# A change to a kernel

A Trainium2 kernel in Tile. Each change is traced through the code before it is run; then its result is given, and at the end why.

## The inputs

From the reference program:

~~~python
D_MODEL = 1024
BATCH = 1
SEQ = 1024
DEPTH = 2
N_MIXERS = 2
CONV_WIDTH = 3
HEAD_DIM = 64
N_Q_HEADS = D_MODEL // HEAD_DIM
N_KV_HEADS = 4
GROUP = N_Q_HEADS // N_KV_HEADS
WINDOW = 128
BLOCK = 128
D_FF = ((8 * D_MODEL // 3 + 255) // 256) * 256
QKV_WIDTH = (N_Q_HEADS + 2 * N_KV_HEADS) * HEAD_DIM
N_CONV_LAYERS = (DEPTH + 1) // 2
N_ATTN_LAYERS = DEPTH // 2
EPS = 1e-6
kernel_name = "hybrid_shortconv_swa_sink_alibi_swiglu"
_drawn_inputs = setup_inputs
def setup_inputs(seed: int = 0) -> dict:
    key = jax.random.key(seed)
    ks = jax.random.split(key, 14)
    f32 = jnp.float32
    d = D_MODEL
    def w(k, shape, fan_in):
        return jax.random.normal(k, shape, f32) * (fan_in ** -0.5)
    return {
        "x": jax.random.normal(ks[0], (BATCH, SEQ, d), f32),
        "conv_w_in": w(ks[1], (N_CONV_LAYERS, d, 3 * d), d),
        "conv_w": w(ks[2], (N_CONV_LAYERS, CONV_WIDTH, d), CONV_WIDTH),
        "conv_w_out": w(ks[3], (N_CONV_LAYERS, d, d), d),
        "attn_w_qkv": w(ks[4], (N_ATTN_LAYERS, d, QKV_WIDTH), d),
        "attn_q_gain": 1.0 + 0.05 * jax.random.normal(ks[5], (N_ATTN_LAYERS, HEAD_DIM), f32),
        "attn_k_gain": 1.0 + 0.05 * jax.random.normal(ks[6], (N_ATTN_LAYERS, HEAD_DIM), f32),
        "attn_sinks": 0.5 * jax.random.normal(ks[7], (N_ATTN_LAYERS, N_Q_HEADS), f32),
        "attn_w_o": w(ks[8], (N_ATTN_LAYERS, N_Q_HEADS * HEAD_DIM, d), N_Q_HEADS * HEAD_DIM),
        "norm_mixer": 1.0 + 0.05 * jax.random.normal(ks[9], (DEPTH, d), f32),
        "norm_ffn": 1.0 + 0.05 * jax.random.normal(ks[10], (DEPTH, d), f32),
        "ffn_w_gate_up": w(ks[11], (DEPTH, d, 2 * D_FF), d),
        "ffn_w_down": w(ks[12], (DEPTH, D_FF, d), D_FF),
    }
def setup_inputs(seed=0):
    import zlib
    import numpy as np
    out = dict(_drawn_inputs(seed))
    spreads = {}
    factors = {'attn_q_gain': 6.288, 'attn_k_gain': 6.275, 'attn_sinks': 200.0}
    for name, (base, spread) in spreads.items():
        noise = np.random.default_rng([zlib.crc32(name.encode()), seed]).standard_normal(out[name].shape)
        drawn = base * np.exp(spread * noise) if base else spread * noise
        out[name] = __import__('jax').numpy.asarray(drawn.astype(out[name].dtype))
    for name, factor in factors.items():
        out[name] = (out[name] * factor).astype(out[name].dtype)
    return out
~~~

## The kernel

This version passes the check below. Parts that the changes do not touch are left out, as marked.

~~~python
import heapq
from collections import deque
from contextlib import ExitStack
from types import SimpleNamespace
import concourse.bass as bass
import concourse.tile as tile
from concourse import mybir
from concourse._compat import with_exitstack
F32 = mybir.dt.float32
F32R = mybir.dt.float32r
AF = mybir.ActivationFunctionType
ALU = mybir.AluOpType
P = 128
D = 1024
T = 1024
NK = D // P
NB = T // P
HD = 64
NH = 16
DFF = 2816
NF = DFF // P
# ... lines 22 to 36 left out
C_ID = C_HALF + 2
C_DIST = C_ID + P
SUB = P // 2
KEYS = 3 * SUB
C_END = C_DIST + KEYS
LAG = 6
QUERY_ORDER = (0, 5, 2, 6, 1, 3, 4)
# ... lines 44 to 50 stand in the diff
KINDS = 7
SUMS = {2: 3, 3: 0, 5: 2, 6: 1}
GROUP = 4
HALF = T // 2
RING = 8
PAIRS = NF // 2
SLOTS = (PAIRS + 1) // 2
# ... lines 58 to 60 left out
def trunk_kernel(ctx: ExitStack, tc: tile.TileContext, xT, small, w_in, w_out, w_q, w_v, w_o, w_gu, w_dn, out):
    nc = tc.nc
    sb = ctx.enter_context(tc.tile_pool(name="sb", bufs=1))
# ... lines 64 to 66 left out
    def slot(tag, shape=(P, D), dtype=F32, bufs=1):
        uid[0] += 1
        return sb.tile(list(shape), dtype, tag=tag, name=f"{tag}_{uid[0]}", bufs=bufs)
    def pair_slot(tag):
        return slot(tag, (P, 2, D), F32R)
    def bank(tag):
        uid[0] += 1
        return pm.tile([P, 512], F32, tag=tag, name=f"{tag}_{uid[0]}", bufs=4 if tag == "acc" else 1)
    def plain(ap):
        return ap.bitcast(F32)
    class Weights:
# ... lines 78 to 87 left out
        def load(self, src, k0, n):
            c = slice(k0 * P, (k0 + n) * P)
            nc.sync.dma_start(self.raw[:, c].rearrange("p (k c) -> p k c", c=P), src)
        def load_pairs(self, src, k0, n):
            c = slice(k0 * P, (k0 + n) * P)
            p = slice(k0 // 2 * P, (k0 + n + 1) // 2 * P)
# ... lines 94 to 97 left out
        def split(self, k0, n, hi_eng, lo_eng):
            c = slice(k0 * P, (k0 + n) * P)
            if self.hi is None:
                self.alloc()
            if hi_eng is act:
                act.copy(self.hi[:, c], self.raw[:, c])
            else:
                hi_eng.tensor_copy(self.hi[:, c], self.raw[:, c])
            lo_eng.tensor_tensor(self.lo[:, c], self.raw[:, c], plain(self.hi)[:, c], ALU.subtract)
    def load_w(src, n, hi_eng=act, lo_eng=dve):
# ... lines 108 to 111 left out
    SPARE = ("P0", "P1")
    class Acc:
        def __init__(self, tags=("acc", "acc")):
            self.parts = [(bank(tags[h]), slice(h * 512, h * 512 + 512)) for h in (0, 1)]
        def half(self, h):
            return self.parts[h][0]
    def product_step(ps, w, xs, k, first, last):
        wh = w.hi[:, k * P : (k + 1) * P]
        wl = w.lo[:, k * P : (k + 1) * P]
        for j in (0, 1):
            for h in (0, 1):
                c = slice(h * 512, h * 512 + 512)
                pe.matmul(ps.half(h), wh, xs[:, j, c], start=first and j == 0, stop=False)
            yield
        for h in (0, 1):
            c = slice(h * 512, h * 512 + 512)
            pe.matmul(ps.half(h), wl, xs[:, 0, c], start=False, stop=last)
        yield
    def product(ps, w, operands, n=None):
# ... lines 131 to 136 left out
    def times(out_t, ps, in1):
        for src, c in ps.parts:
# ... lines 139 to 144 left out
        slot(tag, bufs=2)
# ... lines 146 to 149 left out
    X = [slot(f"X{k}") for k in range(NK)]
# ... lines 151 to 155 left out
    def finish_x(stage, m, first, hi_eng=act, ss_eng=pool, parts=1):
# ... lines 157 to 161 left out
        cs = [slice(i * D // parts, (i + 1) * D // parts) for i in range(parts)]
        for c in cs:
            if hi_eng is act:
# ... lines 165 to 167 left out
        for c in cs:
            dve.scalar_tensor_tensor(xs[:, 1, c], X[m][:, c], g, plain(xs[:, 0, c]), ALU.mult, ALU.subtract)
        if first:
            state["ss"] = slot("G1")
            act.activation(state["ss"], X[m], AF.Square)
        else:
            sq = slot(("G2", "G11")[m % 2])
# ... lines 175 to 184 left out
    def token_r():
        r = slot("r", (P, NB))
        m = slot("rs_m", (P, NB))
        for h in range(2):
            c = slice(h * 4, h * 4 + 4)
# ... lines 190 to 194 left out
        ps = bank("P3")
# ... lines 196 to 203 left out
        hi, lo = slot("G3", dtype=F32R), slot("G4", dtype=F32R)
# ... lines 205 to 220 left out
        for src, c in ps.parts:
# ... lines 222 to 224 left out
        ps = Acc()
# ... lines 226 to 230 left out
    def conv_layer(follow):
# ... lines 232 to 246 left out
        ps = bank("P3")
# ... lines 248 to 276 left out
        line = Line()
        at = line.at
        line.end = -2 * 18 * MM
# ... lines 280 to 282 left out
        rows = [None, None]
# ... lines 284 to 299 left out
        for u in (0, 2):
            dst = [out_sums[i, u : u + 2][:, :, 0 : 4 * P] for i in range(4)]
            parts = [[w_out[2 * (u + i) + r][:, c] for i in (0, 1)] for r in (0, 1) for c in (0, 1)]
# ... lines 303 to 335 left out
        def keep(name, ps, tag, t):
            it = {}
            def copy(i):
                if not it:
                    it["x"] = slot(tag)
                act.copy(it["x"][:, halves[i]], ps.half(i))
# ... lines 342 to 351 left out
        def part(p, odd, h):
            return lambda: X[2 * p + odd][:, halves[h]]
        def t2(p):
            def get():
                if p // 2 not in T2:
                    T2[p // 2] = slot("WL", (P, 2, HALF), bufs=2)
                return T2[p // 2][:, p % 2]
# ... lines 359 to 552 left out
        back("b0", "G10", t + 40.0)
# ... lines 554 to 557 left out
        back("c1", "G11", t + 48.0)
        at(t + 58.5, gate_back, 1, "c1")
        back("c0", "G10", t + 60.0)
        at(t + 70.5, gate_back, 0, "c0")
        Z, put_z = operands_of(
            line,
            {
                0: ("A0", "A1"),
# ... lines 566 to 568 left out
                4: ("A0", "A1"),
# ... lines 570 to 588 left out
        def lead_in(done):
            s = line.end
            def add_by_dma(to, of):
                nc.gpsimd.dma_start(to(), of(), accum_op=ALU.add)
# ... lines 593 to 600 left out
            for p in range(4):
# ... lines 602 to 609 left out
                if p < 3:
                    t_1, t_c, t_2, t_3, t_4 = ((-4.4, 0.2, 1.6, 3.6, 8.2), (-3.5, 1.2, 2.6, 4.5, 9.2), (-2.6, 7.6, 9.4, 5.4, 15.0))[p]
                    at(s + t_1, add_by_dma, b11, b12)
                    at(s + t_c, lambda t2=t2, b22=b22: act.copy(t2(), b22()))
# ... lines 614 to 660 left out
        channel_mixer(
# ... lines 662 to 672 left out
            slots=(
                ("XS0", "XS1"),
                ("XS2", "XS3"),
                ("XS4", "XS5"),
                ("A0", "A1"),
                ("XS6", "XS7"),
                ("A2", "A3"),
                ("A4", "A5"),
            ),
        )
# ... lines 683 to 689 stand in the diff
    lo_half, hi_half = slice(0, HALF), slice(HALF, T)
    class Line:
        def __init__(self):
            self.end = 0.0
            self.parts = []
            self.heap = []
            self.n = 0
        def at(self, t, f, *args):
            self.n += 1
            heapq.heappush(self.heap, (t, self.n, f, args))
        def work(self, n, f, *args):
            self.parts.append((self.end, f, args))
# ... lines 702 to 706 left out
        def run(self):
            for t, f, args in self.parts:
# ... lines 709 to 725 left out
    def added_sums(dst, parts, line, t, gap):
        def copy(i):
            if isinstance(parts[i], list):
                for j, part in enumerate(parts[i]):
                    nc.sync.dma_start(dst[i][j], part)
            else:
                nc.sync.dma_start(dst[i], parts[i])
        def add(to, of):
            nc.gpsimd.dma_start(dst[to], dst[of], accum_op=ALU.add)
        for i in range(4):
            line.at(t + 0.5 * gap * i, copy, i)
        for i, (to, of) in enumerate(((0, 2), (2, 3), (3, 0), (1, 3))):
            line.at(t + gap * (2.5 + i), add, to, of)
    def first_added_sums(layer, line, t, gap):
        tile_ = first_sums[layer]
        for u in (0, 2):
            dst = [tile_[i, u : u + 2][:, :, 0 : 4 * P] for i in range(4)]
            parts = [w_gu[layer, r * NF + u : r * NF + u + 2][:, :, c] for r, c in ((0, 0), (0, 1), (1, 0), (1, 1))]
            added_sums(dst, parts, line, t + 0.5 * u * gap, gap)
    def load_pair(it, tag, w1, w2):
        it["raw"] = slot(tag, (P, 2, 2, 4 * P))
        for i, w in enumerate((w1, w2)):
# ... lines 748 to 760 left out
    def split_steps(out_hi, out_lo, raw, lo_eng=dve):
        return (
            lambda: act.copy(out_hi, raw),
            lambda: lo_eng.tensor_tensor(out_lo, raw, plain(out_hi), ALU.subtract),
        )
    def split_steps_of_minus(out_hi, out_lo, raw, lo_eng=dve):
        return (
            lambda: act.activation(out_hi, raw, AF.Copy, scale=-1.0),
            lambda: lo_eng.scalar_tensor_tensor(out_lo, raw, -1.0, plain(out_hi), ALU.mult, ALU.subtract),
        )
    def scheme(line, ring_tags, before=None):
        at = line.at
# ... lines 773 to 805 left out
        def granule_work(it, n, ops_of, j, bank_of, start, stop):
            for e in range(n):
                def three(e=e):
# ... lines 809 to 811 left out
                    c = slice(e * P, (e + 1) * P)
# ... lines 813 to 817 left out
        def ring_granule(n, ops_of, j, bank_of, start, stop, src=None, raw_of=None, room=None, split=True, lo_eng=dve, lead=LEAD):
            it = {}
            t = line.end
            if src is not None:
# ... lines 822 to 826 left out
            if split and room is None:
                at(line.end, lambda: ring.append(it["tag"]))
            return it
        def bank_at(u, name, tag):
            def get():
                if (u, name) not in units:
                    units[u, name] = bank(tag)
                return units[u, name]
# ... lines 835 to 849 left out
        def put(k, p, src, t, lo_eng=dve, minus=False):
# ... lines 851 to 861 left out
    def channel_mixer(layer, next_stage, src_of, operands, raw_tags, extra_tags, keep_tags, slots, begin_with=(), first_w=None, line=None, lead_in=None, before=None, follow=None):
        line = line or Line()
        at = line.at
# ... lines 865 to 979 left out
            dve.scalar_tensor_tensor(X[m][:, c], X[m][:, c], g, units["rows", h], ALU.mult, ALU.mult)
# ... lines 981 to 1287 left out
        for m in range(GROUP):
            dst = [down_sums[layer][m][i][:, 0 : PAIRS * P] for i in range(4)]
            parts = [w_dn[layer, 2 * m + r][:, c] for r in (0, 1) for c in (0, 1)]
            added_sums(dst, parts, line, steady_begins + 75.0 * m, 9.0)
        if layer == 0:
            first_added_sums(1, line, begin + 10.0, 18.0)
            for i, (u, n) in enumerate(((0, 2), (2, 2), (KEYS_AS_PAIR, 1))):
                dst = [q_sums[s, u : u + n][:, :, 0 : 4 * P] for s in range(4)]
                parts = [w_q[e, u : u + n][:, :, r] for e in (0, 1) for r in (0, 1)]
# ... lines 1297 to 1336 left out
        for k in range(1, KINDS):
            if k == KINDS - 1 and next_stage is not None:
                t = line.end
                for i, (m, h) in enumerate([(m, 0) for m in range(NK)] + [(m, 1) for m in range(1, NK, 2)]):
# ... lines 1341 to 1349 left out
    def after_silu(op):
        issue_behind(op, state["silu"], "of use to the attention layer only")
    def attention_layer():
        line = yield
        at = line.at
# ... lines 1355 to 1359 left out
        def constants():
            dve.tensor_scalar(sinks, sinks, -1.0, None, ALU.mult)
            dve.scalar_tensor_tensor(qkg, qkg, 1.0 / HD**0.5, cst[:, C_KG : C_KG + 1], ALU.mult, ALU.mult)
# ... lines 1363 to 1367 left out
        def head_mean(st):
            m = slot("hr_m", (P, NB, 2), bufs=2)
            dve.scalar_tensor_tensor(
                m,
                st[:, 0 : 2 * NB].rearrange("p (b h) -> p b h", h=2),
                1.0 / HD,
                it["eps"].unsqueeze(2).to_broadcast([P, NB, 2]),
# ... lines 1375 to 1378 left out
        def head_log(m):
            y = slot("hr_y", (P, NB, 2), bufs=3)
            act.activation(y, m, AF.Ln)
            return y
        def head_guess(y, inv):
            act.activation(y, y, AF.Exp, scale=-0.5)
            t = slot("hr_t", (P, NB, 2), bufs=2)
            dve.tensor_tensor(t, y, y, ALU.mult)
            if inv is not None:
                dve.tensor_tensor(y, y, inv.unsqueeze(1).to_broadcast([P, NB, 2]), ALU.mult)
# ... lines 1389 to 1396 left out
        def operand_sums(p, tags, t):
# ... lines 1398 to 1401 left out
            def first():
                if len(tags) == 2:
                    s["tiles"] = [slot(tag, (P, 2, 2, HALF), F32R) for tag in tags]
                    s["t"] = [a[:, i] for a in s["tiles"] for i in (0, 1)]
# ... lines 1406 to 1414 left out
            def sum_(i):
                raw = s["raw"]
                of, g, less = (
# ... lines 1418 to 1422 left out
                dve.scalar_tensor_tensor(raw[i], of, g, less, ALU.mult, ALU.subtract)
            def hi(i):
                act.copy(s["t"][i][:, 0], s["raw"][i])
            def lo(i):
                dve.tensor_tensor(s["t"][i][:, 1], s["raw"][i], plain(s["t"][i][:, 0]), ALU.subtract)
            def store_one(i):
                nc.gpsimd.dma_start(q_ops[p, i], plain(s["t"][i]).rearrange("p j c -> p (j c)"))
            def store(i):
                dst = q_ops[p, 2 * i : 2 * i + 2].rearrange("k p c -> p k c")
                nc.gpsimd.dma_start(dst, plain(s["tiles"][i]).rearrange("p k j c -> p k (j c)"))
            at(t, first)
            for n, i in enumerate((0, 2, 1, 3)):
# ... lines 1435 to 1439 left out
        def project_v(q):
            ps = []
            for i in range(4):
                if i % 2 == 0:
                    pb = bank("acc")
                ps.append(pb[:, (i % 2) * 256 : (i % 2) * 256 + 256])
                t = slice((4 * q + i) * P, (4 * q + i + 1) * P)
                for k in range(NK):
                    wh, wl = it["wv"][k // 4]
                    c = slice((k % 4) * 256, (k % 4) * 256 + 256)
# ... lines 1450 to 1453 left out
        def keep_v(q, pair):
            if pair == 0:
                v.append(slot(f"A{4 + q}", (P, 4, NKV, 2, HD), F32R))
            two = []
            for i in (2 * pair, 2 * pair + 1):
                src = it["v", q][i].rearrange("p (g d) -> p g d", d=HD)
# ... lines 1460 to 1463 left out
            for hi, lo, src, rb in two:
                dve.scalar_tensor_tensor(lo, src, rb, plain(hi), ALU.mult, ALU.subtract)
        kz = {}
        def spread(eng, wide, y):
            copy = act.copy if eng is act else eng.tensor_copy
            copy(wide.rearrange("p (b h d) -> p b h d", b=4, h=2), y.unsqueeze(3).to_broadcast([P, 4, 2, HD]))
        def turn_blocks(pb, wide):
            for b in range(4):
                t = slice(b * P, (b + 1) * P)
                pe.transpose(pb[:, t], wide[:, t], ident)
        def scale_rows(raw, wide, q, pb):
            turn_blocks(pb, wide)
            c = slice(q * 512, q * 512 + 512)
            dve.tensor_tensor(raw[:, c], raw[:, c], pb, ALU.mult)
        s_bufs = []
        def score_buffers():
            g2 = slot("G2")
            s_bufs.append(slot("s0", (P, 2 * KEYS)))
# ... lines 1482 to 1489 stand in the diff
            def load(name, src, n, t):
                def f():
                    it[name] = Weights()
                    nc.sync.dma_start(it[name].raw.rearrange("p (k c) -> p k c", k=n), src)
                at(t, f)
            def split_v(q):
                raw = it["wv", q].raw
                hi, lo = (slot(f"G{8 + 2 * i + q}", dtype=F32R) for i in (0, 1))
                dve.tensor_copy(hi, raw)
                dve.tensor_tensor(lo, raw, plain(hi), ALU.subtract)
                it.setdefault("wv", []).append((hi, lo))
            t = begin
# ... lines 1502 to 1508 stand in the diff
            operand_sums(0, ("A2", "A3"), t - 4.6)
            operand_sums(1, ("A0", "A1"), t + 1.5)
            operand_sums(2, ("A4", "A5"), t + 8.0)
            def mean():
                ps = bank("P3")
                for b in range(NB):
                    c = slice(b % 4 * P, (b % 4 + 1) * P)
                    pe.matmul(ps[:, b : b + 1], state["ss", b // 4][:, c], ones, start=True, stop=True)
                it["ps"] = ps
            def token_rows():
                m = slot("rs_m", (P, NB))
                it["r"], it["eps"] = slot("r", (P, NB)), slot("eps_r", (P, NB))
                dve.tensor_scalar(m, it["ps"][:, 0:NB], 1.0 / D, EPS, ALU.mult, ALU.add)
                dve.tensor_scalar(it["eps"], m, EPS, None, ALU.mult)
                rsqrt(it["r"], m, (P, NB))
            def part(g, e, i):
# ... lines 1525 to 1528 left out
                rows, rest = (slice(x * HD, (x + 1) * HD) for x in (e, 1 - e))
                if i == 0:
                    act.copy(hi[rows, e, :], raw[rows, :])
                elif i == 1:
                    dve.tensor_copy(hi[rest, e, :], raw[rows, :])
                elif i == 2:
                    eng = dve if (g, e) == (0, 0) else pool
                    eng.tensor_tensor(lo[rows, e, :], raw[rows, :], plain(hi[rows, e, :]), ALU.subtract)
                else:
                    act.copy(lo[rest, e, :], plain(lo[rows, e, :]))
            it["part"] = part
# ... lines 1540 to 1547 left out
            operand_sums(3, ("G8", "G10", "G9", "G11"), line.end + 0.1)
            first_pairs()
        Q = {}
        O = {}
# ... lines 1552 to 1555 left out
        parts = {}
        PV = {}
# ... lines 1558 to 1564 left out
        def pair_rooms():
# ... lines 1566 to 1570 left out
            g0 = slot("G0", (P, 2, 4 * P))
            rooms["raws"] = [x[:, i] for x in (wr, g0) for i in (0, 1)]
            rooms["grans"] = wl + [rooms["spare"], slot("G2", (P, 2, 4 * P), F32R)]
            rooms["banks"] = [bank(f"P{i}") for i in range(3)]
# ... lines 1575 to 1578 left out
        def load_granule(j):
# ... lines 1580 to 1584 left out
            elif j == len(seq):
                nc.sync.dma_start(raw_room(j).rearrange("p (k c) -> p k c", c=P), w_o[0][:, 0 : len(early), :])
        def split_granule(j, hi_eng=dve, lo_eng=pool):
            g, raw = gran_room(j), raw_room(j)
            act.copy(g[:, 0], raw) if hi_eng is act else hi_eng.tensor_copy(g[:, 0], raw)
            lo_eng.tensor_tensor(g[:, 1], raw, plain(g[:, 0]), ALU.subtract)
# ... lines 1591 to 1593 left out
        def raw_of_even(u):
            name = "key" if u == KEYS_AS_PAIR else "query"
            if name not in even_raw:
                even_raw[name] = slot("G1" if u == KEYS_AS_PAIR else "G7")
# ... lines 1598 to 1600 left out
        def raw_of_odd(u):
            if u == KEYS_AS_PAIR:
                if 1 not in key_raw:
                    key_raw[1] = slot("X6")
# ... lines 1605 to 1607 left out
            if not last_raw:
                both = slot("XS7", (P, 2, D))
                last_raw[0] = both[:, 0], both[:, 1]
            return last_raw[0]
        def finish(u, k, soon):
# ... lines 1613 to 1616 left out
            if k == 0:
                soon(lambda: act.copy(held(1), ps()))
            if k == 5:
                soon(lambda: act.activation(held(0), ps(), AF.Copy, scale=-1.0))
            if k == 2:
                soon(lambda: act.copy(even(1), ps()))
# ... lines 1623 to 1633 left out
        def three(j, p, x):
            u, k = seq[j]
            ps, g = bank_of(u, k), gran_room(j)
            c = slice(p * P, (p + 1) * P)
            begin, end = k in (0, 1, 4, 5) and p == 0, p == NK // 2 - 1
            for i, (w, b) in enumerate(((0, 0), (0, 1), (1, 0))):
                pe.matmul(ps, g[:, w, c], x[:, b, :], start=begin and i == 0, stop=end and i == 2, skip_group_check=True)
                yield
        def first_pairs():
# ... lines 1643 to 1645 left out
            def squares(g, h):
                if h == 0:
                    s["side", g] = slot(f"G{5 + g}")
                c = halves_of[h]
                act.activation(s["side", g][:, c], key_raw[g][:, c], AF.Square)
            def stats(g):
                s["st", g] = bank("P3")
                head_stats(s["st", g], s["side", g], 0, NB)
# ... lines 1654 to 1660 left out
            def wide(g, q):
                spread(act, s["side", g][:, halves_of[q]], s["y", g][:, 4 * q : 4 * q + 4, :])
            def rows(g, q):
                s["rows"] = bank("P3")
                turn_blocks(s["rows"], s["side", g][:, halves_of[q]])
            def scale(g, q):
                raw = key_raw[g][:, halves_of[q]]
                dve.scalar_tensor_tensor(raw, raw, qkg, s["rows"], ALU.mult, ALU.mult)
# ... lines 1669 to 1675 left out
            def stats_work(g):
# ... lines 1677 to 1681 left out
                for q in (0, 1):
                    at(t + 2.4 + 0.6 * q, wide, g, q)
# ... lines 1684 to 1687 left out
            for j in range(n_first):
# ... lines 1689 to 1715 left out
                if j == 9:
                    for i, d in enumerate((0.7, 0.06, 1.6, 3.1)):
                        at(t + d, it["part"], 0, 0, i)
# ... lines 1719 to 1739 left out
            pos["free"] = "P3"
# ... lines 1741 to 1747 left out
            for d, f in ((0, first.rows1), (1, first.hi2), (1.5, first.hi3), (2, first.lo2), (3, first.lo3)):
                agenda.setdefault(d, []).append(f)
        def q_tag(i, h):
            crossed = ("G5", "G4") if i // 2 % 2 == 0 else ("G4", "G5")
            return ("G3", crossed[0])[h] if i % 2 == 0 else (crossed[1], "G6")[h]
        def keep_q(i, raw_of, side=None, later=0, steps=False):
            t = {}
# ... lines 1755 to 1761 stand in the diff
                if "st" not in t:
                    t["st"] = bank(pos["free"])
                for b in range(b0, b0 + n, 2):
                    head_stats(t["st"], t["side"][b // 4][:, b % 4 * P : (b % 4 + 2) * P], b, 2)
            def mean():
                t["m"] = head_mean(t["st"])
                t["y"] = head_log(t["m"])
# ... lines 1769 to 1772 left out
            def halves(e):
                rows = [slice(0, HD), slice(HD, P)]
                return rows[e], rows[1 - e]
            def raw_half(h, rows):
                return t["raw"][rows, h * 512 : h * 512 + 512].rearrange("p (s q) -> p s q", q=SUB)
            def part_hi(h, e):
                rows, _ = halves(e)
                if e == 0:
                    Q.setdefault(i, []).append(slot(q_tag(i, h), (P, 8, 2, SUB), F32R))
                act.copy(Q[i][h][rows, :, e, :], raw_half(h, rows))
            def part_lo(h, e, eng=pool):
                rows, rest = halves(e)
                q = Q[i][h]
                eng.tensor_tensor(q[rest, :, e, :], raw_half(h, rows), plain(q)[rows, :, e, :], ALU.subtract)
            rows_of = lambda h: scale_rows(t["raw"], t["side"][h], h, bank(pos["free"]))
            wide_of = lambda h: spread(pool, t["side"][h], t["y"][:, 4 * h : 4 * h + 4, :])
            if steps:
                shared = lambda h: spread(act, t["side"][h], t["y"][:, 4 * h : 4 * h + 4, :])
# ... lines 1791 to 1827 left out
            ):
                for f in fs:
                    plan(d + later, f)
        def key_blocks(b):
            return [1] if b == 0 else [0, 1]
        def sub_keys(b, sub):
            s = 2 * b + sub
            k0 = max(s - 2, 0) * SUB
            return k0, (s + 1) * SUB - k0
        def scores(i, b):
            hi, lo = kz[i // 4]
            g = i // 2 % 2
            ps = bank("P0").rearrange("p (e c) -> p e c", e=2)
            for sub in (0, 1):
                k0, n = sub_keys(b, sub)
                kc = slice(k0, k0 + n)
                q = Q[i][b // 4][:, (2 * b + sub) % 8].rearrange("p e q -> p (e q)")
                pe.matmul(ps[:, sub, 0:n], q, hi[:, g, kc], start=True, stop=False)
                pe.matmul(ps[:, sub, 0:n], q, lo[:, g, kc], start=False, stop=True)
            S[i, b] = {"ps": ps}
        def maxima(i, b):
# ... lines 1849 to 1853 left out
            for sub in (0, 1):
                _, n = sub_keys(b, sub)
                end = (1 + sub) * KEYS
                live = s[:, end - n : end]
                mx = least[i // 2, b // 4][:, (2 * b + sub) % 8, i % 2 : i % 2 + 1]
                dve.tensor_tensor_reduce(
                    live,
                    u["ps"][:, sub, 0:n],
# ... lines 1862 to 1870 left out
        def exponents(i, b):
# ... lines 1872 to 1874 left out
            for sub in (0, 1):
                live = u["live"][sub]
                den = sums[i // 2, b // 4][:, (2 * b + sub) % 8, i % 2 : i % 2 + 1]
                act.activation(live, live, AF.Exp, bias=u["mx"][sub], scale=-1.0, accum_out=den)
        def turn(i, b):
            u = S.pop((i, b))
            own, pos["free"] = ("P1", "P3") if i % 2 else ("P3", "P1")
            ps = bank(own)
            for blk in range(b == 0, 3):
                c = slice(blk * P, (blk + 1) * P)
# ... lines 1885 to 1893 stand in the diff
                parts[p, b] = [slot(part_tag(p, b, l), (P, 3, 2, P), F32R) for l in (0, 1)]
            f = int(b == 0)
            act.copy(parts[p, b][0][:, f:, e, :], PT[i, b][:, f:3])
        def turn_lo(i, b):
            p, e = i // 2, i % 2
            f = int(b == 0)
# ... lines 1900 to 1919 stand in the diff
                        O[p, h] = slot(f"G{8 + 2 * p + h}", (P, 2, HALF))
                else:
# ... lines 1922 to 1935 stand in the diff
                t = least[p, h]
                tiles = sinks[:, 2 * p : 2 * p + 2]
                pool.tensor_tensor(t, t, tiles.unsqueeze(1).to_broadcast([P, 8, 2]), ALU.subtract)
                act.activation(t, t, AF.Exp)
                pool.tensor_tensor(sums[p, h], sums[p, h], t, ALU.add)
            def wide():
                d = sums[p, h]
                if k == 0:
                    dve.reciprocal(d, d)
                it["wide"] = slot("s1", (P, HALF))
                spread(pool, it["wide"], d[:, 4 * k : 4 * k + 4, :])
            def rows():
                it["ps"] = bank(pos["free"])
                turn_blocks(it["ps"], it["wide"])
            def scale():
                c = slice(k * 2 * P, (k + 1) * 2 * P)
                o = O[p, h][:, :, c].rearrange("p e (s q) -> p s e q", q=SUB)
                dve.tensor_tensor(o, o, it["ps"].rearrange("p (s e q) -> p s e q", s=4, q=SUB), ALU.mult)
            return wide, rows, scale, sink
        due = {}
        divisions = {}
        for p in range(NK // 2):
            for h in (0, 1):
                for k in (0, 1):
                    *steps, sink = divide_steps(p, h, k)
                    divisions[p, h, k] = wide, rows, scale = steps
# ... lines 1962 to 1964 left out
                    due.setdefault(n - 2, []).append(wide)
                    due.setdefault(n, []).extend([rows, scale])
        for n in due:
            due[n].sort(key=lambda f: f.__name__ == "wide")
        units = [(2 * p + e, b) for p in range(NK // 2) for b in range(NB) for e in range(2)]
        NU = len(units)
        pos = {"n": -LAG, "step": 0, "free": "P1", "piece": 0, "values": None}
        agenda = {}
        def plan(d, f):
            agenda.setdefault(pos["step"] + d, []).append(f)
        def planned_early():
            for f in agenda.pop(pos["step"] - 0.5, []):
                f()
        def planned():
            for f in agenda.pop(pos["step"], []):
                f()
            pos["step"] += 1
        def step(work, full=True):
            n = pos["n"]
            pos["n"] += full
            at = lambda d, f: f(*units[n - d]) if full and 0 <= n - d < NU else None
            def value(d, sub):
                if full and 0 <= n - d < NU and (n - d) % 2 == 0:
                    i, b = units[n - d]
                    values(i // 2, b, sub)
            def rest(d, e):
                if (n - d) % 2 == e:
                    at(d, keep_o)
            pos["piece"] = 0
            def piece():
                next(work, None)
                pos["piece"] += 1
# ... lines 1997 to 2006 stand in the diff
                "H": lambda: at(2, turn_hi),
                "L": lambda: at(2, turn_lo),
                "P": piece,
                "k": planned_early,
                "K": planned,
            }
            for c in ORDER:
                calls[c]()
        o_split = {}
        def split_o(i, tag, d):
            o_split[i] = pair_slot(tag)
            for h in (0, 1):
                hi, lo = split_o_half(i, h, pool)
                plan(d + h, hi)
                plan(d + h + 0.5, lo)
        def split_o_half(i, h, lo_eng):
            hi, lo = (o_split[i][:, j, h * HALF : h * HALF + HALF] for j in (0, 1))
            raw = lambda: O[i // 2, h][:, i % 2, :]
            return (
                lambda: act.copy(hi, raw()),
                lambda: lo_eng.tensor_tensor(lo, raw(), plain(hi), ALU.subtract),
# ... lines 2028 to 2030 left out
        def soon(f):
            plan(-0.5 if pos["piece"] == 0 else 0, f)
# ... lines 2033 to 2035 left out
        def room(n):
            if n >= 4 and n < 8:
                if n not in first_rooms:
                    first_rooms[n] = slot(("G8", "G10", "G11", "G9")[n - 4], (P, 2, HALF), F32R)
# ... lines 2040 to 2042 left out
        def load_operand(n):
            if n < len(loads):
                k, p = loads[n]
                src = q_ops[p, STREAMED.index(k)].rearrange("p (j c) -> p j c", c=HALF)
                nc.sync.dma_start(plain(room(n)), src)
        def after_use(n):
            if n < 4:
                load_operand(n + 8)
            elif n == 4:
                load_operand(12)
            elif n >= 8:
                load_operand(n + 5)
        def work_of_pairs():
            n = 0
            for j in range(n_first, len(seq)):
                u, k = seq[j]
                plan(0, lambda j=j: split_granule(j + 1, dve, pool) if j > n_first else None)
                if j > n_first:
                    load_granule(j + 2)
                for p in range(NK // 2):
# ... lines 2063 to 2065 left out
                    for i in range(3):
# ... lines 2067 to 2071 left out
                        if i == 2 and p == NK // 2 - 1:
# ... lines 2073 to 2075 left out
                            if k == 4:
                                raw, side = raw_of_odd(u)
                                keep_q(2 * u + 1, lambda raw=raw: raw, side, later=-0.5)
                        if n % 7 in (2, 4, 5, 0):
                            yield
        keys_and_values()
        yield
        E = mybir.EngineType
        with tc.manual_schedule(engines={E.PE, E.Activation, E.DVE, E.Pool, E.SP}):
            rooms["banks"] = [bank("acc") for _ in range(4)]
# ... lines 2086 to 2094 stand in the diff
                for i, n in ((0, 34), (1, 37), (2, 39), (3, 41)):
                    if pos["n"] == n:
                        split_o(i, ("A0", "XS1", "XS3", "XS5")[i], 0)
                step(work)
            run(work)
            pos["values"] = None
            j = len(seq)
            w = SimpleNamespace(hi=gran_room(j)[:, 0], lo=gran_room(j)[:, 1])
            todo = [late[0], late[1]]
            free = ["XS4", "XS7"]
            first_w = {}
            for m in range(NK):
                acc = Acc()
                work = product(acc, w, o_split, len(early))
                for k in range(len(early)):
# ... lines 2110 to 2117 stand in the diff
                        for t, tag in ((NK - 2, "XS0"), (NK - 1, "XS2")):
                            o_split[t] = pair_slot(tag)
                            for i, f in enumerate(split_o_half(t, 0, dve)):
                                plan(0.5 + i, f)
                        both = slot("WR", (P, 2, len(late) * P), bufs=2)
                        for t, tag in enumerate(("WH", "WL")):
                            raw = both[:, t]
                            nc.sync.dma_start(raw.rearrange("p (k c) -> p k c", c=P), w_o[t][:, len(early) :, :])
                            first_w[t] = {"w": slot(tag, (P, 2, len(late) * P), F32R, bufs=2)}
                            for i, f in enumerate(split_steps(first_w[t]["w"][:, 0], first_w[t]["w"][:, 1], raw)):
                                plan(1 + t + 0.5 * i, f)
                    step(work, full=(k != REST or m in (1, 2, 4, 5, 6)) and pos["n"] < NU + 5)
# ... lines 2130 to 2132 left out
                plan(0, lambda m=m, acc=acc: add_x(m, acc))
                w = w_next
            assert pos["n"] == NU + 5 and not todo
# ... lines 2136 to 2139 left out
        for e in (0, 1):
            wide, rows, scale = divisions[NK // 2 - 1, 1, e]
            hi, lo = split_o_half(NK - 2 + e, 1, dve)
            begin_with += [(0.0 + 2.7 * e, wide), (2.6 + 2.5 * e, rows), (2.6 + 2.5 * e, scale), (6.5 + 1.2 * e, hi), (7.5 + 1.2 * e, lo)]
        channel_mixer(
# ... lines 2145 to 2152 left out
            keep_tags=("WH", "WL", "A1", "A3", "A4"),
            slots=(
# ... lines 2155 to 2160 left out
                ("A2", "A1"),
# ... lines 2162 to 2177 left out
def _small(inp):
    import numpy as np
    f = np.float32
    def cols(v):
        return v.reshape(-1, P).T
    c = np.zeros((P, C_END), f)
    gains = [inp["norm_mixer"][0], inp["norm_ffn"][0], inp["norm_mixer"][1], inp["norm_ffn"][1]]
    for s, g in enumerate(gains):
# ... lines 2186 to 2188 left out
    c[:, C_SINK : C_SINK + NK] = np.repeat(inp["attn_sinks"][0][HEADS].reshape(NK, 2).T, SUB, axis=0)
# ... lines 2190 to 2193 left out
    c[:, C_NEGS : C_NEGS + NK] = np.repeat((-slopes).astype(f).reshape(NK, 2).T, SUB, axis=0)
    c[:, C_ONES] = 1.0
    c[:HD, C_HALF] = 1.0
    c[HD:, C_HALF + 1] = 1.0
    c[:, C_ID : C_ID + P] = np.eye(P, dtype=f)
    d = np.arange(P)[:, None] % SUB + P - np.arange(KEYS)[None, :]
    c[:, C_DIST : C_DIST + KEYS] = np.where((d >= 0) & (d < P), -d.astype(f), f(MASKED))
    return c
def _layout(inp):
    import numpy as np
    qkv = inp["attn_w_qkv"][0]
    rows = np.arange(NH * HD).reshape(NH, HD)
    q_cols = rows[HEADS].reshape(-1)
    o_rows = rows[HEADS].reshape(NK // 2, 2, 2, HD).transpose(0, 2, 1, 3).reshape(-1)
    qk = np.concatenate([qkv[:, q_cols], qkv[:, NH * HD : NH * HD + 256]], axis=1)
    wv = qkv[:, NH * HD + 256 :]
    return {
        "xT": np.ascontiguousarray(inp["x"][0].T),
# ... lines 2212 to 2214 left out
        "w_q": _pair_tiles(qk).reshape(NK // 2 + 1, 2, P, 2, 4 * P).swapaxes(0, 1).copy(),
# ... lines 2216 to 2221 left out
def kernel(**inputs):
# ... lines 2223 to 2231 left out
    args.append(nc.dram_tensor("out_0", (D, T), F32, kind="ExternalOutput").ap())
# ... lines 2233 to 2235 left out
    return np.ascontiguousarray(r.results[0]["out_0"].T)[None]
~~~

## The check

Each version is built for the chip and then run in the instruction-level simulator with its race detector on. The run must end, and the outputs must be finite and agree with the reference within bounds. A version can fail by a data race, a semaphore race, a deadlock, NaN or inf, wrong values, a read of memory that it has not written, or a refusal by the build. The simulator fills memory that was never written with NaN and refuses most reads of bytes that still belong to an earlier tile. Tile gives a tile its slot at its first write; tiles of one tag take their slots in the order in which the code first writes them, while other ready work may be reordered; a deadlock over slots is found when the kernel is built.

## Change 1, to the kernel above

~~~diff
--- before.py
+++ after.py
@@ -44,7 +44,7 @@
 KEY_ORDER = (0, 1, 5, 2, 6, 3, 4)
 KEYS_AS_PAIR = 4
 STREAMED = (5, 2, 3, 4)
-ORDER = "vSPVTMEDkoPHLOPK"
+ORDER = "oSPTMEDkPHLVOPK"
 EARLY = 4
 REST = 2
 WARM = 9
@@ -683,7 +683,7 @@
     q_sums = tc.dram_tile((4, GROUP + 1, P, 5 * P), F32, name="s4")
     q_ops = tc.dram_tile((4, 4, P, D), F32, name="q_ops")
     xres = [tc.dram_tile((P, T), F32, name=f"xres{m}") for m in range(NK)]
-    x_aside = {m: tc.dram_tile((P, T), F32, name=f"x_aside{m}") for m in range(NK - 3, NK)}
+    x_aside = {m: tc.dram_tile((P, T), F32, name=f"x_aside{m}") for m in range(2, NK)}
     first_sums = [tc.dram_tile((4, GROUP, P, 5 * P), F32, name=f"s1_{l}") for l in range(2)]
     down_sums = [[tc.dram_tile((4, P, (PAIRS + 1) * P), F32, name=f"s2_{l}_{u}") for u in range(GROUP)] for l in range(2)]
     hidden = [[tc.dram_tile((KINDS, 2, P, HALF), F32, name=f"h_{l}_{i}") for i in range(SLOTS)] for l in range(2)]
@@ -1482,8 +1482,8 @@
             s_bufs.extend(g2[:, h * 512 : h * 512 + 2 * KEYS] for h in (0, 1))
             for s in s_bufs:
                 pool.memset(s[:, KEYS : KEYS + SUB], 0.0)
-        def last_x_back():
-            for m in x_aside:
+        def x_back(*tiles):
+            for m in tiles:
                 X[m] = slot(f"X{m}")
                 nc.sync.dma_start(X[m], x_aside[m])
         def keys_and_values():
@@ -1502,7 +1502,7 @@
             at(t - 150.0, act.preload_act_table_set, "natural_log_exp_and_others")
             at(t - 20.0, constants)
             for m in x_aside:
-                at(t + 9.0 + 2.0 * (m - NK + 3), lambda m=m: nc.sync.dma_start(x_aside[m], X[m]))
+                at(t + 9.0 + 2.0 * (m - 2), lambda m=m: nc.sync.dma_start(x_aside[m], X[m]))
             for q in (0, 1):
                 load(("wv", q), w_v[:, 4 * q : 4 * q + 4, :], 4, t + (-14.0, -12.5)[q])
                 at(t + (-9.3, -6.6)[q], split_v, q)
@@ -1755,7 +1755,7 @@
             def squares(h):
                 if "raw" not in t:
                     t["raw"] = raw_of()
-                    wide = slot("X5" if i % 2 else q_tag(i, 1)) if side is None else side
+                    wide = slot("X2" if i % 2 else q_tag(i, 1)) if side is None else side
                     t["side"] = [wide[:, h * 512 : h * 512 + 512] for h in (0, 1)]
                 act.activation(t["side"][h], t["raw"][:, h * 512 : h * 512 + 512], AF.Square)
             def stats_of(b0=0, n=NB):
@@ -1885,9 +1885,29 @@
                 pe.transpose(ps[:, c], u["s"][:, c], ident)
             PT[i, b] = ps.rearrange("p (k c) -> p k c", c=P)
         def part_tag(p, b, lo):
-            if b % 2 == 0:
-                return ("G0", "G8" if p == NK // 2 - 1 else "X7")[lo]
-            return ("G9" if p == NK // 2 - 1 else "X6", "G1")[lo]
+            if p == NK // 2 - 1:
+                return (("G0", "G8"), ("G9", "G11"))[b % 2][lo]
+            return (("G0", "X7"), ("X3", "X4"))[b % 2][lo]
+        padded = {}
+        def pad_rooms(p):
+            if p == 0:
+                both = slot("A1", (P, 2, NB, 2 * HD), F32R)
+                padded[0] = both[:, 0], both[:, 1]
+            elif p == 2:
+                padded[2] = padded[1]
+            else:
+                tags = ("G1", "X5") if p == 1 else ("G10", "G1")
+                padded[p] = [slot(tag, (P, NB, 2 * HD), F32R) for tag in tags]
+            if p != 2:
+                pool.memset(plain(padded[p][0])[SUB:P], 0.0)
+                pool.memset(plain(padded[p][1])[0:SUB], 0.0)
+        def load_padded(p, q):
+            if p not in padded:
+                pad_rooms(p)
+            for sub in (0, 1):
+                rows = slice(sub * SUB, (sub + 1) * SUB)
+                src = plain(v[q])[rows, :, p].rearrange("p b l d -> p b (l d)")
+                nc.sync.dma_start(plain(padded[p][sub])[rows, 4 * q : 4 * q + 4], src)
         def turn_hi(i, b):
             p, e = i // 2, i % 2
             if e == 0:
@@ -1900,20 +1920,18 @@
             hi, lo = parts[p, b]
             dve.tensor_tensor(lo[:, f:, e, :], PT.pop((i, b))[:, f:3], plain(hi)[:, f:, e, :], ALU.subtract)
         def values(p, b, sub):
+            own = lambda blk: v[blk // 4][:, blk % 4, p].rearrange("p l d -> p (l d)")
+            half_of = lambda blk: padded[p][sub][:, blk]
             if sub == 0:
                 ps = pos["values"] if b % 2 and pos["values"] else bank("P2")
                 PV[p, b] = ps.rearrange("p (s e c) -> p s e c", s=2, e=2)
-                terms = [(b - 1, 0, slice(0, P)), (b, 1, slice(0, SUB))]
+                terms = [(b - 1, 0, own), (b, 1, half_of)]
             else:
-                terms = [(b, 2, slice(0, P)), (b - 1, 1, slice(SUB, P))]
-                if pos["n"] > NU:
-                    PV[p, b, 1] = bank("P0").rearrange("p (s e c) -> p s e c", s=2, e=2)
-            terms = [t for t in terms if t[0] >= 0]
-            ps = PV.get((p, b, sub), PV[p, b])[:, sub]
-            todo = [(blk, k, rows, part) for blk, k, rows in terms for part in parts[p, b]]
-            for n, (blk, k, rows, part) in enumerate(todo):
-                vb = v[blk // 4][rows, blk % 4, p].rearrange("p l d -> p (l d)")
-                pe.matmul(ps, vb, part[rows, k], start=n == 0, stop=n == len(todo) - 1)
+                terms = [(b, 2, own), (b - 1, 1, half_of)]
+            ps = PV[p, b][:, sub]
+            todo = [(of(blk), part[:, k]) for blk, k, of in terms if blk >= 0 for part in parts[p, b]]
+            for n, (vb, moved) in enumerate(todo):
+                pe.matmul(ps, vb, moved, start=n == 0, stop=n == len(todo) - 1)
             if b == 0 and sub == 0:
                 if p < 2:
                     for h in (0, 1):
@@ -1922,14 +1940,11 @@
                     both = slot(("A2", "XS6")[p - 2], (P, 2, 2, HALF))
                     O[p, 0], O[p, 1] = both[:, 0], both[:, 1]
         def keep_o(i, b):
+            ps = PV[i // 2, b][:, :, i % 2].rearrange("p s (e q) -> p s e q", q=SUB)
             rows = slice((i % 2) * HD, (i % 2 + 1) * HD)
             o = O[i // 2, b // 4][rows, :, (b % 4) * P : (b % 4 + 1) * P].rearrange("p e (s q) -> p s e q", q=SUB)
-            own = PV.get((i // 2, b, 1))
-            for s in (slice(0, 2),) if own is None else (slice(0, 1), slice(1, 2)):
-                ps = own if own is not None and s.start else PV[i // 2, b]
-                ps = ps[:, s, i % 2].rearrange("p s (e q) -> p s e q", q=SUB)
-                act.copy(o[:, s], ps[0:HD])
-                dve.tensor_tensor(o[:, s], ps[HD:P], o[:, s], ALU.add)
+            act.copy(o, ps[0:HD])
+            dve.tensor_tensor(o, ps[HD:P], o, ALU.add)
         def divide_steps(p, h, k):
             it = {}
             def sink():
@@ -1997,10 +2012,9 @@
             calls = {
                 "S": lambda: at(0, scores),
                 "T": lambda: at(2, turn),
-                "v": lambda: value(5, 0),
-                "V": lambda: value(6, 1),
-                "o": lambda: rest(6, 0),
-                "O": lambda: rest(5, 1),
+                "V": lambda: [value(4, 0), value(5, 1)],
+                "O": lambda: rest(5, 0),
+                "o": lambda: rest(5, 1),
                 "M": lambda: at(0, maxima),
                 "E": lambda: at(1, exponents),
                 "D": lambda: [f() for f in due.pop(n, [])] if full else None,
@@ -2086,9 +2100,11 @@
             pos["values"] = rooms["banks"][3]
             for n in (5, 6, 7):
                 load_operand(n)
-            for d, g, e in ((3, 0, 1), (5.5, 1, 0), (7, 1, 1)):
-                for i, dd in enumerate((0, 0, 1.5 if g == 0 else 1, 4.5 if g == 0 else 3)):
+            for d, g, e in ((8, 0, 1), (25, 1, 0), (30, 1, 1)):
+                for i, dd in enumerate((0, 0.5, 1.5, 3.5)):
                     plan(d + dd, lambda g=g, e=e, i=i: it["part"](g, e, i))
+            for d, p, q in ((1, 0, 0), (3, 0, 1), (14, 1, 0), (15, 1, 1), (32, 2, 0), (45, 2, 1), (50, 3, 0), (51, 3, 1)):
+                plan(d, lambda p=p, q=q: load_padded(p, q))
             keep_q(1, lambda: rooms["odd"], later=-1)
             work = work_of_pairs()
             for _ in range(NB * (NK - 2)):
@@ -2110,8 +2126,8 @@
                     if m + 1 < NK and k == 0:
                         w_next = Weights()
                         w_next.load(w_o[m + 1][:, 0 : len(early), :], 0, len(early))
-                    if m == 2 and k == 0:
-                        last_x_back()
+                    if m in (1, 3) and k == 0:
+                        x_back(*((2,) if m == 1 else (3, 4, 5, 6, 7)))
                     if todo and pos["n"] >= 2 * NB * (todo[0] // 2 + 1) + 8:
                         split_o(todo.pop(0), free.pop(0), 0)
                     if m == NK - 1 and k == 0:
~~~

### Trace

1. Hunks in order.
 - ORDER: the first value call, `v`, goes; `V` stands after `HL`; `o` is first.
 - `x_aside`: DRAM copies for X2 to X7.
 - `x_back(*tiles)`: reloads X tiles on `nc.sync`.
 - Store times follow `m - 2`.
 - `squares`: side tile in X2 instead of X5.
 - `part_tag`: G0/X7, X3/X4, and G0/G8, G9/G11 for p=3. New `padded`: A1 (p=0), G1/X5 (p=1, shared with p=2), G10/G1 (p=3); Pool memsets and SP loads.
 - `values`: full 128-row operands, no P0 bank.
 - `keep_o`: one copy and one add.
 - `calls`: lags 4/5.
 - Plan times for `part` and `load_padded`.
 - `x_back` at m=1 and m=3.

2. Clock. `pos` starts with `"n": -LAG`, LAG=6, and step 0; `K`, last in ORDER, increments the step. The first loop runs 8*6=48 full steps, so step s has n=s-6 and the loop ends with n=42. For the output loop, EARLY=4 suggests four k per m; k=2 of m=0, 3, 7 is non-full. Counting: m=0 gives 42→45, m=1→49, m=2→53, m=3→56, m=4→60, m=5→64, m=6→68, m=7 capped at 69. That meets `assert pos["n"] == NU + 5` with NU=64, so the count is consistent with it. Hence step 50 is m=0, k=2 (not full); step 52 is m=1, k=0 (n=45); step 56 is m=2, k=0 (n=49); step 57 has n=50.

3. Are zero-padded operands the same sum? Block 1 of the turned scores holds sub 0's last 64 keys in rows 0:64 and sub 1's first 64 in rows 64:128. For sub=0, `padded[p][0]` has v in rows 0:64 and zeros in 64:128; sub=1 is the mirror. The unwanted rows meet zeros. For b=0, sub 1's first 64 columns begin zeroed by `pool.memset(s[:, KEYS : KEYS + SUB], 0.0)` and later hold finite exponentials, so the product is zero. The arithmetic is sound.

4. Shapes: `v[q]` is (P,4,NKV,2,HD); the source is [64,4,128], and so is the destination `[rows, 4q:4q+4]`. Same partitions on both sides, dim 0 only. Pool memsets touch SBUF only. A 768-element part fits a 1024-element X slot. Legal.

5. PSUM order: `keep_o` for odd unit 16p+2b+1 runs at n=16p+2b+6 through `o`, first in the step; the next block's bank, `bank("P2")` or, for an odd block while it is set, `pos["values"]`, is taken in `V` of that same step. The bank is read out before reuse. For the even unit, `O` follows `V`, so sub 1 is written by then. This closes.

6. X tags: X2 is reloaded at step 52. X3 to X7 are reloaded at m=3, n=53; the last p=2 use of the parts and of X5 is values(2,7,1) at n=32+14+5=51. Those precede. X6 is `key_raw[1]`, whose last `part` is at step 33.5. Order is met. Whether A1 is free at step 1 depends on left-out lines.

7. Is each `load_padded` between the last read of the old data and the first read of the new? p=0: steps 1 and 3, first read n=4 (step 10). p=1: steps 14 and 15, first read n=20 (step 26). p=2 overwrites p=1's tile, by `padded[2] = padded[1]`, with q=0 at step 32, that is after `V` of n=26. The remaining p=1 reads of blocks 0 to 3 are sub 1, which takes block b-1: b=3 at n=27 reads block 2, and b=4 at n=16+8+5=29 reads block 3. Both come after the load in code order. Tile's tracking makes those matmuls wait for the load, so no race results, but rows 64:128 of blocks 2 and 3 then belong to p=2. Queries in sub 1 of blocks 3 and 4 get 64 keys' values from another kv head. That is a finite error. q=1 at step 45 (n=39) is after the last p=1 read (n=35) and before n=44; it is fine.

8. The p=3 load is at step 50, and `pad_rooms(3)` opens `("G10", "G1")`. Who still holds those tags? G10 is O[1,0]; its last printed reader is `split_o(3, ...)` from n=41, whose h=0 lo is at step 47.5. G10 is free by then. G1 is `padded[1][0]`, also `padded[2][0]`, the sub 0 tile. Its readers continue: values(2,7,0) is at n=32+14+4=50, step 57. The tag has `bufs=1`, so the new tile's first write must wait for that matmul.

9. Does that wait close a cycle? At step 50 Pool issues the memset of the G1 tile, and `nc.sync.dma_start(plain(padded[p][sub])[rows, ...], src)` goes on SP for sub=1 into the same tile. The block is `tc.manual_schedule(engines={E.PE, E.Activation, E.DVE, E.Pool, E.SP})`, so each queue keeps code order. The Trainium skill's DMA page says that semaphore waits happen on the issuing sequencer, not in the DMA engines; SP thus stands at this DMA.

10. What does SP issue next? After the loads of `load_padded(3, 1)` at step 51, at step 52 (m=1, k=0): `w_next.load(w_o[m + 1][:, 0 : len(early), :], 0, len(early))`, which is `nc.sync.dma_start` of w_o[2]. It lies behind the blocked load. After m=1, `w = w_next`, and `work = product(acc, w, o_split, len(early))` for m=2 issues its first matmuls through `P` at step 56. PE therefore needs w_o[2] at step 56, before it reaches values(2,7,0) at step 57.

11. The cycle: PE's product for m=2 waits for the split of w_o[2]; that waits for SP's load; SP is held by the p=3 load into G1; G1 waits for PE's values(2,7,0); PE has that behind the product. The skill states that matmuls start and complete in program order, so PE cannot pass it. Could other ready work be brought forward? Not on these engines, whose order is manual. Pool is held as well by the memset, along with every later Pool spread and part.

12. Does the cycle depend on the exact offset? It needs the p=3 load on SP ahead of w_o[2]'s load, and the last G1 read after the first m=2 product matmul. `K` at step 50 precedes m=1's k=0 by two steps, and n=50 is the second trip of m=2. The count in step 2 fixes both. The cycle is closed by printed lines.

13. Weighing: two faults follow. The early p=2 overwrite would give wrong values in a run that ends. The G1 reuse by p=3 makes PE and SP wait on each other on every schedule allowed here, and a slot deadlock is found at the build, before any value is compared. The forecast is a deadlock over the G1 slot, with wrong values behind it.

Verdict before the run: it deadlocks (chance of passing: 4 in 100).

### Result

The version deadlocked.

~~~text
DeadlockException: Deadlock detected!
Tile G1_1446_10206 (needed by I-10210, InstDMACopy from kernel.py::1910) is waiting for a slot of tag 'G1' of pool 'sb' (bufs=1); all of that tag's slots are held by G1_1243_8776.
Tile G5_1460_10278 (needed by I-10279, InstTensorCopy from kernel.py::1782) is waiting for a slot of tag 'G5' of pool 'sb' (bufs=1); all of that tag's slots are held by G5_1359_9625.
If the tiles on a line above must be live at the same time, raise bufs= for their tag or give some of them another tag.
  line 2249, in kernel: with tile.TileContext(nc) as tc:
~~~

## Trying a fix

Steps 8 to 11 found it: G1_1446 is `padded[3][0]`, opened at step 50, and I-10210 is its load at line 1910; G1_1243 is `padded[1][0]`, read until step 57. The G5 line is a follow-on wait. Step 7's early p=2 load is mended too.

~~~diff
--- before.py
+++ after.py
@@ -2104,5 +2104,5 @@
                 for i, dd in enumerate((0, 0.5, 1.5, 3.5)):
                     plan(d + dd, lambda g=g, e=e, i=i: it["part"](g, e, i))
-            for d, p, q in ((1, 0, 0), (3, 0, 1), (14, 1, 0), (15, 1, 1), (32, 2, 0), (45, 2, 1), (50, 3, 0), (51, 3, 1)):
+            for d, p, q in ((1, 0, 0), (3, 0, 1), (14, 1, 0), (15, 1, 1), (36, 2, 0), (45, 2, 1), (57, 3, 0), (58, 3, 1)):
                 plan(d, lambda p=p, q=q: load_padded(p, q))
             keep_q(1, lambda: rooms["odd"], later=-1)
~~~

At step 57 `K` follows `V`, so the last G1 read is already queued, and p=3 first reads at step 59, n=52. Step 36 follows p=1's last read of blocks 0 to 3 at step 35 and precedes p=2's first at step 42. The margins are narrow but ordered. The later `x_back` reloads and the tags in left-out lines remain the risk, since the first deadlock could have hidden a fault there. Chance of passing: 77 in 100.

The patched version passed the check.

The run confirms that the patched version passes; it was not run on a chip. It tested neither the p=2 move nor the p=3 move alone. The tile is misnamed: `("G10", "G1")` makes G1_1446 `padded[3][1]`; its first read is at n=55, step 63, and step 59 is G10's. The patch cures the fault: the p=3 loads start seven steps later, G10's without need. Another tag for `padded[3][1]` was another place to act.

## Why change 1 failed

The tag `"G1"` has one slot, given at a tile's first write and free only after the old tile's last read; `padded[2] = padded[1]` puts off that read. The check's statement and the code's `bufs=1` give the one slot and its taking at the first write; the message shows it still held by the old tile. Before the change G1 carried the odd blocks' low parts, and each `turn_lo` that first wrote a new one came after the matmuls reading the old one in code order.

On a chip. The build stops while the instructions are being ordered, so no program exists and nothing reaches a chip.

The trace in hindsight. The forecast was right. Step 8 decided it, and steps 9 to 11 closed a cycle that holds on the printed lines but for the split of w_o[2], which rests on left-out ones; step 12's "The cycle is closed by printed lines" says too much there.

Step 11's "Pool is held as well by the memset" is unconfirmed: the message names the DMA, no Pool instruction. Where PE stopped first is not shown either. By `q_tag`, G5 passes from `Q[4][1]` to `Q[7][0]`, so PE likely stood before scores(4,7), n=46, step 53, earlier than step 56.

Step 6 lists X2 but never tests its side-tile use. Step 7's overwrite recounts correctly (reads at n=27 and n=29 after the step-32 load, n=26); no run showed its wrong values, and the patched version no longer has it.

To carry over. When a tag whose slots are all held is reused, find the last reader of the tile that must give up its slot, aliases included; then check whether any queue that the new write blocks carries, behind that write, anything that the reader's engine needs first, directly or through another engine.
